# A change to a kernel

A Trainium2 kernel in Tile for eight cores. Each change is traced through the code before it is run; then its result is given, and at the end why.

## The reference

~~~python
import jax, jax.numpy as jnp
from jax import lax
import numpy as np
D_MODEL = 1024
BATCH = 1
SEQ = 512
DEPTH = 1
N_Q_HEADS = 16
N_KV_HEADS = 2
HEAD_DIM = 64
Q_PER_KV = N_Q_HEADS // N_KV_HEADS
WINDOW = 128
BLOCK = 128
ROPE_THETA = 500000.0
ROPE_DIM = HEAD_DIM // 4
ATTN_W = N_Q_HEADS * HEAD_DIM
KV_W = N_KV_HEADS * HEAD_DIM
CONV_CH = D_MODEL
CONV_WIDTH = 31
D_FF = 2816
PLE_DIM = 256
EPS = 1e-6
NEG_INF = -1e30
SPLIT_SIZES = (ATTN_W, KV_W, KV_W, 2 * CONV_CH, 2 * D_MODEL)
D_IN = sum(SPLIT_SIZES)
kernel_name = "hybrid_swa_sink_conformer_conv_macaron_ple"
def rmsnorm(x, g):
    xf = x.astype(jnp.float32)
    y = xf * lax.rsqrt(jnp.mean(xf * xf, axis=-1, keepdims=True) + EPS) * g.astype(jnp.float32)
    return y.astype(x.dtype)
def layernorm(x, g, b):
    xf = x.astype(jnp.float32)
    mu = jnp.mean(xf, axis=-1, keepdims=True)
    xc = xf - mu
    var = jnp.mean(xc * xc, axis=-1, keepdims=True)
    y = xc * lax.rsqrt(var + EPS) * g.astype(jnp.float32) + b.astype(jnp.float32)
    return y.astype(x.dtype)
def swiglu(h, w_gu, w_down):
    g, u = jnp.split(h @ w_gu, 2, axis=-1)
    return (jax.nn.silu(g) * u) @ w_down
def partial_rope(t, cos, sin):
    half = ROPE_DIM // 2
    t1 = t[..., :half]
    t2 = t[..., half:ROPE_DIM]
    rot = jnp.concatenate([t1 * cos - t2 * sin, t2 * cos + t1 * sin], axis=-1)
    return jnp.concatenate([rot.astype(t.dtype), t[..., ROPE_DIM:]], axis=-1)
def rope_tables(seq):
    inv_freq = ROPE_THETA ** (-jnp.arange(0, ROPE_DIM, 2, dtype=jnp.float32) / ROPE_DIM)
    ang = jnp.arange(seq, dtype=jnp.float32)[:, None] * inv_freq[None, :]
    return jnp.cos(ang)[None, :, None, :], jnp.sin(ang)[None, :, None, :]
def sliding_window_attention(q, k, v, sinks):
    B, S = q.shape[0], q.shape[1]
    nb = S // BLOCK
    qb = q.reshape(B, nb, BLOCK, N_KV_HEADS, Q_PER_KV, HEAD_DIM)
    def band(t):
        tb = t.reshape(B, nb, BLOCK, N_KV_HEADS, HEAD_DIM)
        prev = jnp.concatenate([jnp.zeros_like(tb[:, :1]), tb[:, :-1]], axis=1)
        return jnp.concatenate([prev, tb], axis=2)
    kb, vb = band(k), band(v)
    scale = HEAD_DIM ** -0.5
    s = jnp.einsum('bnqhgd,bnkhd->bnhgqk', qb, kb,
                   preferred_element_type=jnp.float32) * scale
    qi = jnp.arange(BLOCK)[:, None]
    kj = jnp.arange(2 * BLOCK)[None, :]
    delta = qi + BLOCK - kj
    kpos = jnp.arange(nb)[:, None, None] * BLOCK + kj[None] - BLOCK
    valid = (delta >= 0) & (delta < WINDOW) & (kpos >= 0)
    s = jnp.where(valid[None, :, None, None], s, NEG_INF)
    sink = sinks.astype(jnp.float32).reshape(N_KV_HEADS, Q_PER_KV)[None, None, :, :, None, None]
    m = jnp.maximum(jnp.max(s, axis=-1, keepdims=True), sink)
    pr = jnp.exp(s - m)
    denom = jnp.sum(pr, axis=-1, keepdims=True) + jnp.exp(sink - m)
    o = jnp.einsum('bnhgqk,bnkhd->bnqhgd', pr / denom, vb.astype(jnp.float32))
    return o.reshape(B, S, ATTN_W).astype(q.dtype)
def causal_depthwise_conv(u, w_dw, b_dw):
    up = jnp.pad(u, ((0, 0), (CONV_WIDTH - 1, 0), (0, 0)))
    y = lax.conv_general_dilated(up, w_dw[:, None, :], window_strides=(1,), padding='VALID',
                                 dimension_numbers=('NWC', 'WIO', 'NWC'),
                                 feature_group_count=CONV_CH)
    return y + b_dw
def setup_float32(seed: int = 0) -> dict:
    key = jax.random.key(0)
    ks = jax.random.split(key, 32)
    def nrm(k, shape, scale):
        return jax.random.normal(k, shape, jnp.float32) * scale
    def gain(k, shape):
        return 1.0 + 0.05 * jax.random.normal(k, shape, jnp.float32)
    L = DEPTH
    return {
        "x": nrm(ks[0], (BATCH, SEQ, D_MODEL), 1.0),
        "p": nrm(ks[1], (DEPTH, BATCH, SEQ, PLE_DIM), 1.0),
        "ffn1_norm": gain(ks[2], (L, D_MODEL)),
        "ffn1_wgu": nrm(ks[3], (L, D_MODEL, 2 * D_FF), D_MODEL ** -0.5),
        "ffn1_wdown": nrm(ks[4], (L, D_FF, D_MODEL), D_FF ** -0.5),
        "mix_norm": gain(ks[5], (L, D_MODEL)),
        "w_in": nrm(ks[6], (L, D_MODEL, D_IN), D_MODEL ** -0.5),
        "q_norm": gain(ks[7], (L, HEAD_DIM)),
        "k_norm": gain(ks[8], (L, HEAD_DIM)),
        "sinks": nrm(ks[9], (L, N_Q_HEADS), 0.5),
        "attn_proj": nrm(ks[10], (L, ATTN_W, D_MODEL), ATTN_W ** -0.5),
        "dw_w": nrm(ks[11], (L, CONV_WIDTH, CONV_CH), CONV_WIDTH ** -0.5),
        "dw_b": nrm(ks[12], (L, CONV_CH), 0.02),
        "conv_ln_g": gain(ks[13], (L, CONV_CH)),
        "conv_ln_b": nrm(ks[14], (L, CONV_CH), 0.02),
        "conv_proj": nrm(ks[15], (L, CONV_CH, D_MODEL), CONV_CH ** -0.5),
        "w_out": nrm(ks[16], (L, D_MODEL, D_MODEL), D_MODEL ** -0.5),
        "ffn2_norm": gain(ks[17], (L, D_MODEL)),
        "ffn2_wgu": nrm(ks[18], (L, D_MODEL, 2 * D_FF), D_MODEL ** -0.5),
        "ffn2_wdown": nrm(ks[19], (L, D_FF, D_MODEL), D_FF ** -0.5),
        "ple_proj": nrm(ks[20], (L, PLE_DIM, D_MODEL), PLE_DIM ** -0.5),
        "ple_norm": gain(ks[21], (L, D_MODEL)),
        "ple_gate_norm": gain(ks[22], (L, D_MODEL)),
        "ple_gate_w": nrm(ks[23], (L, D_MODEL, D_MODEL), D_MODEL ** -0.5),
    }
def reference_float32(x, p, ffn1_norm, ffn1_wgu, ffn1_wdown, mix_norm, w_in, q_norm, k_norm, sinks,
              attn_proj, dw_w, dw_b, conv_ln_g, conv_ln_b, conv_proj, w_out,
              ffn2_norm, ffn2_wgu, ffn2_wdown, ple_proj, ple_norm, ple_gate_norm, ple_gate_w):
    B, S = x.shape[0], x.shape[1]
    cos, sin = rope_tables(S)
    offs = np.cumsum((0,) + SPLIT_SIZES)
    for i in range(DEPTH):
        x = x + 0.5 * swiglu(rmsnorm(x, ffn1_norm[i]), ffn1_wgu[i], ffn1_wdown[i])
        h = rmsnorm(x, mix_norm[i])
        z = h @ w_in[i]
        zq, zk, zv, zc, zg = [z[..., offs[j]:offs[j + 1]] for j in range(len(SPLIT_SIZES))]
        q = rmsnorm(zq.reshape(B, S, N_Q_HEADS, HEAD_DIM), q_norm[i])
        k = rmsnorm(zk.reshape(B, S, N_KV_HEADS, HEAD_DIM), k_norm[i])
        v = zv.reshape(B, S, N_KV_HEADS, HEAD_DIM)
        q = partial_rope(q, cos, sin)
        k = partial_rope(k, cos, sin)
        a = sliding_window_attention(q, k, v, sinks[i]) @ attn_proj[i]
        ca, cb = jnp.split(zc, 2, axis=-1)
        u = ca * jax.nn.sigmoid(cb)
        u = causal_depthwise_conv(u, dw_w[i], dw_b[i])
        c = jax.nn.silu(layernorm(u, conv_ln_g[i], conv_ln_b[i])) @ conv_proj[i]
        ga, gb = jnp.split(zg, 2, axis=-1)
        merged = jax.nn.sigmoid(ga) * a + jax.nn.sigmoid(gb) * c
        x = x + merged @ w_out[i]
        x = x + 0.5 * swiglu(rmsnorm(x, ffn2_norm[i]), ffn2_wgu[i], ffn2_wdown[i])
        e = rmsnorm(p[i] @ ple_proj[i], ple_norm[i])
        gate = jax.nn.sigmoid(rmsnorm(x, ple_gate_norm[i]) @ ple_gate_w[i])
        x = x + gate * e
    return x
_drawn_inputs = setup_float32
def setup_float32(seed=0):
    import zlib
    import numpy as np
    out = dict(_drawn_inputs(seed))
    spreads = {}
    factors = {'ffn1_norm': 2.785,
     'mix_norm': 2.999,
     'q_norm': 8.0,
     'k_norm': 8.0,
     'sinks': 59.437,
     'dw_b': 4.876,
     'conv_ln_g': 3.26,
     'conv_ln_b': 8.0,
     'ffn2_norm': 3.318,
     'ple_gate_norm': 53.808,
     'ple_norm': 8.0}
    for name, (base, spread) in spreads.items():
        noise = np.random.default_rng([zlib.crc32(name.encode()), seed]).standard_normal(out[name].shape)
        drawn = base * np.exp(spread * noise) if base else spread * noise
        out[name] = __import__('jax').numpy.asarray(drawn.astype(out[name].dtype))
    for name, factor in factors.items():
        out[name] = (out[name] * factor).astype(out[name].dtype)
    return out
def setup_inputs():
    return {k: jnp.asarray(v).astype(jnp.bfloat16) for k, v in setup_float32(0).items()}
def reference(**inputs):
    out = reference_float32(**{k: v.astype(jnp.float32) for k, v in inputs.items()})
    return jax.tree.map(lambda v: v.astype(jnp.bfloat16), out)
~~~

## The kernel

This version passes the check below. Parts that the changes do not touch are left out, as marked.

~~~python
import ml_dtypes
import numpy as np
import concourse.bass as bass
from concourse import mybir
BF = mybir.dt.bfloat16
F32 = mybir.dt.float32
FH = mybir.dt.float16
I32 = mybir.dt.int32
AF = mybir.ActivationFunctionType
OP = mybir.AluOpType
AX = mybir.AxisListType
NCORE = 8
S = 512
D = 1024
KB = 8
FF = 2816
FS = FF // NCORE
MB = [128, 128, 96]
NCH = 2
CT = S // NCH
# ... lines 21 to 27 stand in the diff
    return {
        "ffn1_wdown": (None, AW, None),
        "ffn2_wdown": (None, AW, None),
        "dw_w": (None, None, AW),
        "dw_b": (None, AW),
        "sinks": (None, AW),
    }
def _consts():
# ... lines 36 to 43 left out
    ang = np.arange(S, dtype=np.float32)[:, None] * inv[None, :].astype(np.float32)
# ... lines 45 to 47 left out
    rest = np.float32(EPS)
# ... lines 49 to 53 left out
def kernel(tc, ins, outs):
    nc = tc.nc
    out = outs[0]
    V, A, P, T = nc.vector, nc.scalar, nc.gpsimd, nc.tensor
    cb_np, cs_np, eps_np = _consts()
    cb_d = nc.inline_tensor(cb_np, name="cst_b")
    eps_d = nc.inline_tensor(eps_np, name="cst_e")
    cs_d = nc.inline_tensor(cs_np, name="cst_f")
    with (
        tc.sbuf_pool(name="wts", bufs=1) as W,
        tc.sbuf_pool(name="act", bufs=1) as X,
        tc.sbuf_pool(name="tmp", bufs=1) as Y,
        tc.psum_pool(name="pmm", bufs=4) as PM,
        tc.psum_pool(name="psm", bufs=1) as PS,
        tc.psum_pool(name="ptr", bufs=2) as PT,
    ):
        def rx(name, shape, dt=FH):
            return [X.tile(shape, dt, name=f"{name}{h}") for h in range(NCH)]
# ... lines 72 to 75 left out
        r2 = [X.tile([128, NCORE, KB * TS], FH, name="r2_0")]
        r2h = [X.tile([128, NCORE, KB * TS // 2], FH, name=f"r2h{i}") for i in range(2)]
# ... lines 78 to 80 left out
        with tc.collective(replica_groups=[list(range(NCORE))], shared_outs=shared, sems=5 * NCH + 11) as cc:
# ... lines 82 to 86 left out
            def a2a(dst, src):
                exch(dst, src, rearrange="R p S f -> S p R f")
            def ag(dst, src):
                exch(dst, src, repeat="R p f -> S p R f")
            cb = W.tile([128, 640], BF, name="cb")
            cs = W.tile([128, 4, 2, 16], F32, name="cs")
            vecs = W.tile([80, 128], BF, name="vecs")
            g3b = W.tile([128, 3, 64], BF, name="g3b")
# ... lines 95 to 101 stand in the diff
            wd1 = W.tile([128, 3, D], BF, name="wd1")
            wmx = W.tile([128, KB, 768], BF, name="wmx")
            wap = W.tile([128, KB, D], BF, name="wap")
            wcp = W.tile([128, KB, D], BF, name="wcp")
            wou = W.tile([128, KB, D], BF, name="wou")
            wgu2 = wgu1
            wd2 = wd1
            wpp = W.tile([128, 2, D], BF, name="wpp")
            wgt = xw
            warm = W.tile([128, 1], F32, name="warm")
            V.memset(warm[:], 0.0)
            A.activation(warm[:], warm[:], AF.Tanh)
            A.dma_start(out=cb[:, 0:128], in_=cb_d[:, 0:128])
            v1 = W.tile([8, 128], BF, name="v1")
            A.dma_start(out=v1[:], in_=ins["ffn1_norm"][0, :].rearrange("(k p) -> k p", p=128))
            wz = X.tile([128, 128 + S], FH, name="kT")
            V.memset(wz[:], 0.0)
            def warmup(n):
                wp = PT.tile([128, 256], F32, name="wp", tag="tr")
                for _ in range(n):
                    T.matmul(wp[:], wz[:, 0:128], wz[:, 0:256], start=True, stop=True)
            warmup(NWARM)
            sy = nc.sync
            xr = ins["x"][0].rearrange("(t p) f -> p t f", p=128)
            for t in range(2):
                sy.dma_start(out=xs[:, t, :], in_=xr[:, t, :])
# ... lines 128 to 130 left out
            for nm, n in (("dw_b", 1), ("mix_norm", 8), ("ffn2_norm", 8), ("ple_gate_norm", 8),
                          ("ple_norm", 8), ("conv_ln_g", 8), ("conv_ln_b", 8)):
                P.dma_start(out=vecs[nrow:nrow + n, :], in_=ins[nm][0, :].rearrange("(k p) -> k p", p=128))
                vrow[nm] = nrow
                nrow += n
            vec_rows = nrow
            dww = W.tile([31, 128], BF, name="dww")
# ... lines 138 to 146 stand in the diff
                                      mybir.DependencyInfo(mybir.DependencyClass.Sync, mybir.DependencyReason.DATA),
                                      reason="load after exchange")
            def load_gu(wt, src, after=None):
                v = src[0].rearrange("(k p) f -> p k f", p=128)
                for o in range(2):
                    for half in range(2):
                        hold(sy.dma_start(
# ... lines 154 to 162 left out
            load_gu(wgu1, ins["ffn1_wgu"])
            for t in range(2, 4):
                sy.dma_start(out=xs[:, t, :], in_=xr[:, t, :])
            load_dn(wd1, ins["ffn1_wdown"])
            for h in range(NCH):
                sy.dma_start(out=xo[h * TS:(h + 1) * TS, :], in_=ins["x"][0, bass.ds(pid * TS + h * CT, TS), :])
                sy.dma_start(out=pown[h * TS:(h + 1) * TS, :], in_=ins["p"][0, 0, bass.ds(pid * TS + h * CT, TS), :])
            vin = ins["w_in"][0].rearrange("(k p) f -> p k f", p=128)
            pk = pid // 4
            load_sq(wpp, ins["ple_proj"], (0,))
            def load_mx(parts, after=None):
                for c0, src0, n in parts:
                    hold(sy.dma_start(out=wmx[:, :, c0:c0 + n], in_=vin[:, :, bass.ds(src0, n)]), after)
            load_mx([(0, pid * 128, 128), (128, pk * 64 + 1024, 64), (192, pk * 64 + 1152, 64), (256, pid * 128 + 1280, 128)])
            late_mx = [(384, pid * 128 + 2304, 128), (512, pid * 256 + 3328, 256)]
            ident = cb[:, 0:128]
            mask = cb[:, 128:384]
            mask0 = cb[:, 384:640]
# ... lines 181 to 192 stand in the diff
            diag = W.tile([128, NPE[0], 128], BF, name="diag")
            def consts2():
                vt_p = PT.tile([128, 2, 128], BF, name="vt_p", tag="tr")
                T.transpose(vt_p[:, 0, 0:vec_rows], vecs[0:vec_rows, :], ident[0:vec_rows, 0:vec_rows])
                T.transpose(vt_p[:, 1, 0:31], dww[:], ident[0:31, 0:31])
                V.tensor_copy(vt[:], vt_p[:, 0, 0:vec_rows])
                V.tensor_scalar(wdv[:], vt_p[:, 1, 0:31], 0.5, None, OP.mult)
                V.tensor_copy(wdf[:], wdv[:])
                for j0 in range(0, NPE[0], 8):
                    j1 = min(NPE[0], j0 + 8)
                    P.tensor_tensor(
                        diag[:, j0:j1, :],
                        ident.unsqueeze(1).to_broadcast([128, j1 - j0, 128]),
                        wdv[:, j0:j1].unsqueeze(2).to_broadcast([128, j1 - j0, 128]), OP.mult)
            idf4 = W.tile([128, 128], FH, name="idf4")
            lnb = W.tile([128, 8], FH, name="lnb")
            gq = W.tile([128, 8], F32, name="gq")
            def vec(nm):
                return vt[:, vrow[nm]:vrow[nm] + 8]
# ... lines 212 to 215 left out
            g3 = W.tile([128, 3, 64], F32, name="g3")
            def consts3():
                V.tensor_scalar(idf4[:], identh[:], 4.0, None, OP.mult)
                V.tensor_copy(lnb[:], vec("conv_ln_b"))
                V.tensor_scalar(gq[:], vec("ple_gate_norm"), 0.25, None, OP.mult)
                V.tensor_copy(snf[:], snk[:].unsqueeze(2).to_broadcast([128, 2, 2]))
# ... lines 222 to 239 stand in the diff
                t = Y.tile([128, n], F32, name="tt", tag="tt" + tag)
                out = y if out is None else out
                return out, [
                    lambda: V.tensor_scalar(y[:].bitcast(I32), ms.bitcast(I32), -0.5, float(0x5F3759DF), OP.mult, OP.add),
                    lambda: V.tensor_tensor(a[:], y[:], y[:], OP.mult),
                    lambda: V.tensor_tensor(t[:], a[:], ms, OP.mult),
                    lambda: V.tensor_scalar(a[:], t[:], 0.37524651, -1.25158828, OP.mult, OP.add),
                    lambda: V.tensor_tensor(a[:], a[:], t[:], OP.mult),
                    lambda: V.scalar_tensor_tensor(out[:], a[:], 1.87634259, y[:], OP.add, OP.mult)]
            def rsq(ms, n, tag, fill=(), out=None):
                out, ops = rsq_ops(ms, n, tag, out)
                fill = list(fill)
                for i, f in enumerate(ops):
                    f()
                    for g in fill[i:i + 1] if i < 4 else fill[i:] if i == 4 else ():
                        g()
                return out
            def addeps(ss, n, scale, tag):
                ms = Y.tile([128, n], F32, name="ms", tag="ms" + tag)
                V.tensor_scalar(ms[:], ss, scale, EPS, OP.mult, OP.add)
                return ms[:]
            def sumsq(sq, n, tag="sm"):
                pn = (PT if tag == "tr" else PS).tile([128, n], F32, name="pn", tag=tag)
                T.matmul(pn[:], onef[:], epsf[:, 0:n], start=True, stop=False)
                for k in range(KB):
                    T.matmul(pn[:], ones[:], sq[:, k, :], start=False, stop=(k == KB - 1))
                return pn[:]
            class Norm:
                def __init__(self, xT, nm, n):
                    self.xT, self.nm, self.n = xT, nm, n
                def sq(self, xg=None, eng=None, act=True):
                    n = self.n
                    self.q = Y.tile([128, KB, n], BF, name="sq", tag=f"sq{n}", bufs=2 if n == TS else 1)
                    if act == "V":
                        V.tensor_tensor(self.q[:], self.xT, self.xT, OP.mult)
                    elif act:
                        A.activation(self.q[:], self.xT, AF.Square)
                    if xg is None:
                        xg = Y.tile([128, KB, n], F32, name="xg", tag="k2" if n != TS else "k1", bufs=4 if n != TS else 5)
                    self.xg = xg
                    (eng or P).tensor_tensor(xg[:], self.xT, bc(vec(self.nm), n), OP.mult)
# ... lines 281 to 284 left out
                def rs_ops(self):
                    self.r, ops = rsq_ops(self.pn, self.n, f"r{self.n}")
                    self.rb = self.r[:].unsqueeze(1).to_broadcast([128, KB, self.n])
                    return ops
                def rs(self, fill=()):
                    self.r = rsq(self.pn, self.n, f"r{self.n}", fill)
                    self.rb = self.r[:].unsqueeze(1).to_broadcast([128, KB, self.n])
                    return self
                def out(self, outt):
                    return V.tensor_tensor(outt, self.xg[:], self.rb, OP.mult)
                def send(self, dst):
                    hs = Y.tile([128, KB * TS], FH, name="hs", tag="hs")
                    i = self.out(hs[:].rearrange("p (t k) -> p k t", k=KB))
                    ag(dst, hs)
                    return i
                def send2(self, dsts):
                    for c, dst in enumerate(dsts):
                        hs = Y.tile([128, KB * TS // 2], FH, name="hs", tag=f"hs{c}")
                        V.tensor_tensor(hs[:].rearrange("p (t k) -> p k t", k=4), self.xg[:, 4 * c:4 * c + 4], self.rb[:, 4 * c:4 * c + 4], OP.mult)
# ... lines 304 to 338 stand in the diff
                    T.transpose(pt[:, k, :], xo[:, 128 * k:128 * k + 128], ident[0:NCH * TS, 0:NCH * TS])
                A.copy(xres[:].rearrange("p h k t -> p k h t"), pt[:].rearrange("p k (h t) -> p k h t", h=NCH))
            ats = {}
# ... lines 342 to 348 stand in the diff
                pgs = []
                th = Y.tile([128, CT], F32, name="th", tag="th", bufs=3)
                for o in range(2):
                    pgs.append(PM.tile([128, CT], F32, name="pg", tag="mm"))
                    for k in range(KB):
                        c = o * FS + i * 128
                        mm = T.matmul(pgs[o][0:m, :], wgu[:, k, c:c + m], rhs(k), start=(k == 0), stop=(k == KB - 1))
                        firsts.setdefault(key, mm)
# ... lines 357 to 365 stand in the diff
                    return post
                for f in post:
                    f()
            def parts_of(pds, mm, mid=None):
                (a0, _), (b0, _) = pds[0], pds[1]
                for f in (a0, b0):
                    mm(f, (0, 1))
                if mid is not None:
                    mid()
# ... lines 375 to 378 left out
            def down(key, wd, rcv, mid=None):
                at = ats[key]
                snd = Y.tile([128, NCORE, KB * TS], FH, name="snd", tag="snd", bufs=2)
                sv = snd[:].rearrange("p r (f t) -> p f r t", t=TS)
                pd = {}
                def mm(f, ks):
                    b = f // 2
                    if b not in pd:
                        pd[b] = PM.tile([128, 2, CT], F32, name="pd", tag="mm")
                    for i in ks:
                        T.matmul(pd[b][:, f % 2, :], wd[0:MB[i], i, f * 128:f * 128 + 128], at[0:MB[i], i, :],
                                 start=(i == 0), stop=(i == 2))
                for f in parts_of([(f, f + 2) for f in range(0, KB, 2)], mm, mid):
                    src = pd[f // 2][:].rearrange("p j (r t) -> p j r t", t=TS)
                    if f == KB - 2:
                        V.tensor_copy(sv[:, f, :, :], src[:, 0])
                        last = A.copy(sv[:, f + 1, :, :], src[:, 1])
                    elif f % 4 == 0:
                        V.tensor_copy(sv[:, f:f + 2, :, :], src)
                    else:
                        A.copy(sv[:, f:f + 2, :, :], src)
                a2a(rcv, snd)
                return last
            def down_half(key, wd, rcv, hb):
                at = ats[key]
                snd = Y.tile([128, NCORE, KB * HT], FH, name="sndh", tag="snd", bufs=2)
# ... lines 405 to 407 left out
                def mm(f, ks):
# ... lines 409 to 411 left out
                    for i in ks:
                        T.matmul(pd[f0][:, f - f0, :], wd[0:MB[i], i, 128 * f:128 * f + 128],
                                 at[0:MB[i], i, :].rearrange("p (r t) -> p r t", t=TS)[:, :, HT * hb:HT * hb + HT],
# ... lines 415 to 417 left out
                for f0 in parts_of(pds, mm):
                    if f0 == 0:
                        ev(0, 4, A.copy)
                def fin():
                    ev(4, 6, V.tensor_copy)
                    ev(6, 8, A.copy)
                    a2a(rcv, snd)
                return fin
            def folds(rcv, h, eng=V):
                t1 = Y.tile([128, 4, KB * TS], FH, name="t1", tag="k2", bufs=4)
                t2 = Y.tile([128, 2, KB * TS], FH, name="t2", tag="k1", bufs=5)
                t3 = Y.tile([128, KB * TS], F32, name="t3", tag="k1", bufs=5)
                xv = xres[:, h].rearrange("p k t -> p (k t)")
                return [lambda: eng.tensor_tensor(t1[:], rcv[:, 0:4, :], rcv[:, 4:8, :], OP.add),
                        lambda: V.tensor_tensor(t2[:], t1[:, 0:2, :], t1[:, 2:4, :], OP.add),
                        lambda: V.tensor_tensor(t3[:], t2[:, 0, :], t2[:, 1, :], OP.add),
                        lambda: V.scalar_tensor_tensor(xv, t3[:], 0.25, xv, OP.mult, OP.add)]
            def fold(rcv, h):
                return [f() for f in folds(rcv, h)][0]
            def tail_fold(h):
                d = st[h]
                nrm = d["fn"] = Norm(None, "ple_gate_norm", TS)
                nrm.q = Y.tile([128, KB, TS], BF, name="sq", tag=f"sq{TS}", bufs=2)
# ... lines 441 to 443 left out
                for hb, k0, k1 in parts:
                    pf = (PM if hb else PS).tile([128, k1 - k0, HT], F32, name="pf", tag="mm" if hb else "pc")
                    pfs.append(pf)
                    T.matmul(pf[:], idf4[:], d["xr"][:, k0:k1, HT * hb:HT * hb + HT], start=True, stop=False)
                    if hb == 0:
                        yield
                for pf, (hb, k0, k1) in zip(pfs, parts):
                    rv = r2h[hb][:].rearrange("p r (k t) -> p r k t", t=HT)
                    for r in range(NCORE):
                        T.matmul(pf[:], identh[:], rv[:, r, k0:k1, :], start=False, stop=(r == NCORE - 1))
                    V.tensor_tensor(nrm.xg[:, k0:k1, HT * hb:HT * hb + HT], pf[:], bc(gq[:, k0:k1], HT), OP.mult)
                    A.activation(nrm.q[:, k0:k1, HT * hb:HT * hb + HT], pf[:], AF.Square, scale=0.25)
# ... lines 456 to 459 left out
                xh = d["xh"] = Y.tile([128, KB, TS], FH, name="xh", tag="sT")
                yield [lambda pf=pf, hb=hb, k0=k0, k1=k1: V.tensor_scalar(xh[:, k0:k1, HT * hb:HT * hb + HT], pf[:], 0.25, None, OP.mult)
                       for pf, (hb, k0, k1) in zip(pfs, parts)]
# ... lines 463 to 465 left out
            def mixA0(h):
                gv = agv(g1[h])
                ms_ = Y.tile([128, NCORE, 4 * TS], BF, name="msn", tag="k2", bufs=4)
                st[h].update(gv=gv, ms=ms_, mv=ms_[:].rearrange("p r (s t) -> p s r t", t=TS))
                pq = PM.tile([128, 2, CT], F32, name="pq", tag="mm")
                for t in range(2):
                    for k in range(KB):
                        mm_ = T.matmul(pq[:, t, :], gv[:, k, 128 * t:128 * t + 128], wmx[:, k, 0:256],
# ... lines 474 to 477 left out
            def mixA1(h):
                pq = st[h]["pq"]
                sq = Y.tile([128, 2, 192], F32, name="sqq", tag="sqq")
                A.activation(sq[:], pq[:, :, 0:192], AF.Square)
                A.copy(vs[:, 1 + 2 * h:3 + 2 * h, :], pq[:, :, 192:256])
                ss = Y.tile([128, 6], F32, name="ssq", tag="ssq")
                zn = Y.tile([128, 2, 3, 64], F32, name="zn", tag="zn")
                st[h].update(zn=zn, ss=ss)
                return [lambda: V.tensor_reduce(ss[:].rearrange("p (a b) -> p a b", a=2), sq[:].rearrange("p a (b d) -> p a b d", d=64), AX.X, OP.add),
                        lambda: V.tensor_tensor(zn[:].rearrange("p a b d -> p a (b d)"), pq[:, :, 0:192],
                                                g3[:].rearrange("p b d -> p (b d)").unsqueeze(1).to_broadcast([128, 2, 192]), OP.mult)]
            def mixR(h):
                ms = addeps(st[h]["ss"][:], 6, 1.0 / 64, "q")
                st[h]["rs"], ops = rsq_ops(ms, 6, "q")
                return ops
            def mixB(h):
                zn, rs = st[h]["zn"], st[h]["rs"]
                zf = zn[:].rearrange("p a b d -> p (a b) d")
                qk = Y.tile([128, 2, 3, 64], FH, name="qk", tag="k1", bufs=5)
# ... lines 497 to 499 left out
                rb = Y.tile([128, 2, 3, 16], F32, name="rb", tag="rb")
                cst = cs[:, 2 * h:2 * h + 2]
                def f_add():
                    V.tensor_tensor(qk[:, :, :, 0:16], ra[:], rb[:], OP.add)
# ... lines 504 to 506 left out
                fs = [lambda: V.tensor_tensor(zr[:].rearrange("p a b d -> p (a b) d"), zf[:, :, 0:16],
# ... lines 508 to 521 left out
            def mixU1(h):
                pu = st[h]["pu"]
                th = Y.tile([128, CT], F32, name="thu", tag="th", bufs=3)
# ... lines 525 to 532 left out
            def mixT(h):
                qk = st[h]["qk"]
                pt = PT.tile([128, 4, 128], FH, name="pqk", tag="tr")
# ... lines 536 to 543 left out
            def mixS(h, mid=None):
                mx = Y.tile([128, 2, 2], F32, name="mx", tag="mx")
                nm = Y.tile([128, 2, 2], F32, name="nm", tag="nm")
                es = Y.tile([128, 2, 2], F32, name="es", tag="es")
                ls = Y.tile([128, 2, 2], F32, name="ls", tag="ls")
                pr = Y.tile([128, 4, 256], BF, name="pr", tag="k2", bufs=4)
# ... lines 550 to 599 left out
            def mixP1(h, hd):
                d = st[h]
                ls, es = d["ls"], d["es"]
                if hd == 0:
                    d["rd"] = Y.tile([128, 2, 2], F32, name="rd", tag="rd")
                    d["dg"] = Y.tile([128, 4, 128], FH, name="dg", tag="k1", bufs=5)
                rd, dg = d["rd"], d["dg"]
# ... lines 607 to 611 left out
            def mixP2a(h, hd):
                d = st[h]
                pr, dg = d["pr"], d["dg"]
# ... lines 615 to 617 left out
                for i in range(2):
                    for b in range(2):
                        T.matmul(pp[:, 2 * i + b, :], pr[:, 2 * hd + i, 128 * b:128 * b + 128], dg[:, 2 * hd + i, :], start=True, stop=True)
            def mixP2b(h, hd):
                o, pp = st[h]["pT"][:, 4 * hd:4 * hd + 4, :], st[h]["pp", hd]
                if hd == 0 or h == 1:
                    A.copy(o, pp[:])
                else:
                    A.copy(o[:, 0:2], pp[:, 0:2, :])
                    V.tensor_copy(o[:, 2:4], pp[:, 2:4, :])
            def mixP3a(h, eng, mid=None):
                pT, mv, ms_ = st[h]["pT"], st[h]["mv"], st[h]["ms"]
                po = PT.tile([128, CT], F32, name="po", tag="tr")
                for hd in range(2):
                    if hd and mid is not None:
                        mid()
                    for n in range(2):
                        for b in range(2):
                            T.matmul(po[64 * hd:64 * hd + 64, 128 * n:128 * n + 128], vs[:, 2 * h + n + b, :],
                                     pT[:, 2 * (2 * hd + n) + b, :], start=(b == 0), stop=(b == 1))
                return lambda: eng(mv[:, 0, :, :], po[:].rearrange("p (r t) -> p r t", t=TS))
            def mixP3b(h):
                a2a(mr[h], st[h]["ms"])
            def sqmm(ps, w, rhs, fs=range(KB)):
                for f in fs:
                    for k in range(KB):
                        T.matmul(ps[:, f, :], w[:, k, 128 * f:128 * f + 128], rhs(k), start=(k == 0), stop=(k == KB - 1))
            def g4(ap):
                return ap.rearrange("p (r o) t -> p r o t", o=2)
            def postA(h):
# ... lines 648 to 650 left out
                for k in range(KB):
                    mm = T.matmul(pn[:], rmean[:], m[:, k, 1, :], start=(k == 0), stop=(k == KB - 1))
                mu = Y.tile([128, TS], FH, name="mu", tag="mu")
                yc = Y.tile([128, KB, TS], FH, name="yc", tag="k1", bufs=5)
                sq = Y.tile([128, KB, TS], BF, name="sqy", tag="sqy")
                yg = Y.tile([128, KB, TS], FH, name="yg", tag="k1", bufs=5)
                d.update(sq=sq, yg=yg)
                def f2():
                    V.tensor_tensor(yc[:], m[:, :, 1, :], mu[:].unsqueeze(1).to_broadcast([128, KB, TS]), OP.subtract)
                    A.activation(sq[:], yc[:], AF.Square)
                    P.tensor_tensor(yg[:], yc[:], bc(vec("conv_ln_g"), TS), OP.mult)
                return mm, [lambda: V.tensor_copy(mu[:], pn[:]), f2]
            def postB(h):
# ... lines 664 to 668 left out
                m1 = d["m1"] = Y.tile([128, KB, TS], BF, name="m1", tag="m1")
                return lambda: V.scalar_tensor_tensor(g4(m1[:]), d["m"][:, 0:4, 2:4, :], 1.0, g4(d["pa"][:]), OP.add, OP.mult)
            def postM(h):
                st[h]["pv"] = sumsq(st[h]["sq"], TS)
            def postV(h, fill=(), tail=None):
                d = st[h]
                yg = d["yg"]
                rs = rsq(d["pv"], TS, f"r{TS}", fill, Y.tile([128, TS], FH, name="rsv", tag="rsv"))
                V.tensor_tensor(yg[:], yg[:], rs[:].unsqueeze(1).to_broadcast([128, KB, TS]), OP.mult)
                V.tensor_tensor(yg[:], yg[:], bc(lnb[:], TS), OP.add)
                th = Y.tile([128, KB, TS], F32, name="thy", tag="k1", bufs=5)
                A.activation(th[:], yg[:], AF.Tanh, scale=0.5)
# ... lines 681 to 683 left out
                V.scalar_tensor_tensor(sT[:], th[:], 1.0, yg[:], OP.add, OP.mult)
            def postC(h):
# ... lines 686 to 688 left out
                m2 = Y.tile([128, KB, TS], F32, name="m2", tag="k1", bufs=5)
                V.scalar_tensor_tensor(g4(m2[:]), d["m"][:, 4:8, 2:4, :], 1.0, g4(pcv[:]), OP.add, OP.mult)
                mg = d["mg"] = Y.tile([128, KB, TS], BF, name="mg", tag="mg")
                V.scalar_tensor_tensor(mg[:], m2[:], 0.5, d["m1"][:], OP.mult, OP.add)
            def postX(h):
                px = PM.tile([128, KB, TS], F32, name="px", tag="mm")
                sqmm(px, wou, lambda k: st[h]["mg"][:, k, :])
                return lambda: V.scalar_tensor_tensor(xres[:, h], px[:], 0.5, xres[:, h], OP.mult, OP.add)
            eT = X.tile([128, KB, NCH * TS], F32, name="eT")
            pl = {}
            def ple1():
                n = NCH * TS
                pt = PT.tile([128, 2, n], BF, name="ptp", tag="tr")
                for k in range(2):
                    T.transpose(pt[:, k, :], pown[:, 128 * k:128 * k + 128], ident[0:n, 0:n])
                pl["t"] = Y.tile([128, 2, n], BF, name="pTt", tag="pTt")
                V.tensor_copy(pl["t"][:], pt[:])
            def ple2():
                n = NCH * TS
                pe = PM.tile([128, KB, n], F32, name="pe", tag="mm")
                for f in range(KB):
                    for k in range(2):
                        T.matmul(pe[:, f, :], wpp[:, k, 128 * f:128 * f + 128], pl["t"][:, k, :], start=(k == 0), stop=(k == 1))
                er = pl["er"] = X.tile([128, KB, n], F32, name="er", tag="xoer")
                A.copy(er[:], pe[:])
                pl["n"] = Norm(er[:], "ple_norm", n)
            def ple3():
                n = pl["n"].rs()
                V.scalar_tensor_tensor(eT[:], n.xg[:], 0.5, n.rb, OP.mult, OP.mult)
# ... lines 718 to 721 left out
            def finM(h):
                d = st[h]
                d["pgg"] = []
                for c in range(2):
                    pg = PM.tile([128, 4, TS], F32, name="pgg", tag="mm")
                    for f in range(4):
                        for k in range(KB):
                            T.matmul(pg[:, f, :], wgt[:, k, 512 * c + 128 * f:512 * c + 128 * f + 128], d["fn"].xg[:, k, :],
                                     start=(k == 0), stop=(k == KB - 1))
                    d["pgg"].append(pg)
            def finB(h, c):
                d = st[h]
                rb = d["fn"].r[:].unsqueeze(1).to_broadcast([128, 4, TS])
                zf = Y.tile([128, 4, TS], F32, name="zgf", tag="zgf", bufs=2)
                z = Y.tile([128, 4, TS], FH, name="zg", tag="zg", bufs=2)
                V.tensor_tensor(zf[:], d["pgg"][c][:], rb, OP.mult)
                yield
                A.activation(zf[:], zf[:], AF.Tanh, scale=0.5)
                yield
                V.scalar_tensor_tensor(z[:], zf[:], 1.0, eT[:, 4 * c:4 * c + 4, TS * h:TS * h + TS], OP.add, OP.mult)
                d["ot", c] = z
            def finC(h, c):
                d = st[h]
                ot, xh, p0 = d["ot", c], d["xh"], 64 * c
                pt = PT.tile([128, 2, 128], F32, name="ptf", tag="tr")
                for k in range(4):
                    q = p0 + TS * (k // 2)
                    T.matmul(pt[q:q + TS, k % 2, :], xh[:, 4 * c + k, :], identh[:], start=True, stop=False, tile_position=(0, q))
                    T.matmul(pt[q:q + TS, k % 2, :], ot[:, k, :], identh[:], start=False, stop=True, tile_position=(0, q))
                fs = Y.tile([128, 256], BF, name="fs", tag="fs", bufs=2)
                d["fs", c] = fs
                eng = A.copy if c == 0 else V.tensor_copy
                return lambda: eng(fs[p0:p0 + 64, :], pt[p0:p0 + 64, :, :].rearrange("p a b -> p (a b)"))
            def finE(h, a, b):
                ag(frt[h][a:b, :, :], st[h]["fs", a // 64][a:b, :])
            def finD(h, a, eng):
                col = 8 * a
                eng.dma_start(out=out[0, CT * h:CT * h + CT, col:col + 256].rearrange("(r t) f -> t r f", t=TS),
                              in_=frt[h][a:a + TS, :, :])
            def xn(h):
                return lambda k: xnT[:, k, CT * h:CT * h + CT]
# ... lines 763 to 783 stand in the diff
                load_sq(wap, ins["attn_proj"], (0,), i)
                consts3()
                gu1(1, 0)
                ple1()
                fold(r1[0], 0)
                d1 = gu1(1, 1, defer=True)
                n0 = Norm(xres[:, 0], "mix_norm", TS)
                n0.sq()
                for f in d1:
                    f()
                d = gu1(1, 2, mid=n0.mm, defer=True)
                n0.rs([nop, d[0], nop, nop, d[1]])
                i = n0.send(g1[0])
                load_sq(wap, ins["attn_proj"], (2,), i)
# ... lines 798 to 804 stand in the diff
                mixU(0, 0)
                mixU(0, 1)
                ssq, zn = mixA1(0)
                u1 = mixU1(0)
                fl[0]()
                ssq()
# ... lines 811 to 813 left out
                run(R[1:])
# ... lines 815 to 818 left out
                run(fb[2:])
                run(fl[1:3])
# ... lines 821 to 831 left out
                s0, s1, r = sf(0), sf(1), n1.rs_ops()
                s0[0]()
                s0[1]()
                r[0]()
                s0[2]()
                s1[0]()
                r[1]()
                s1[1]()
                r[2]()
                s1[2]()
# ... lines 842 to 847 left out
                run(p[2:])
# ... lines 849 to 853 left out
                run(mixP1(0, 1))
# ... lines 855 to 858 left out
                load_sq(wou, ins["w_out"], (0, 2, 4, 6), i)
                load_gu(wgu1, ins["ffn2_wgu"], i)
                load_dn(wd1, ins["ffn2_wdown"], i)
# ... lines 862 to 865 left out
                run(fp)
# ... lines 867 to 869 left out
                run(R[0:2])
                m1 = postB(0)
# ... lines 872 to 875 left out
                postV(0, [R[2], R[3], R[4], R[5], lambda: (fb[0](), fb[1]())], lambda: run(fb[2:]))
# ... lines 877 to 881 left out
                m1()
# ... lines 883 to 887 left out
                run(sf(0))
                run(sf(1))
# ... lines 890 to 892 left out
                run(mixP1(1, 0))
# ... lines 894 to 899 left out
                n2.rs(mixP1(1, 1))
# ... lines 901 to 909 left out
                A.activation(pl["n"].q[:], pl["n"].xT, AF.Square)
                g2v = [[g[h][:].rearrange("p r (t k) -> p k (r t)", k=4) for g in g2] for h in range(NCH)]
                gu2 = lambda h, i, **kw: gu(("b", h), wgu1, lambda k: g2v[h][k // 4][:, k % 4, :], i, **kw)
                d = gu2(0, 0, defer=True)
# ... lines 914 to 919 left out
                load_sq(wgt, ins["ple_gate_w"], (0, 2, 4, 6), first_of("b", 0))
                gu2(0, 1)
                box = []
                d = gu2(0, 2, mids={(0, 3): lambda: postC(1), (1, 3): lambda: box.append(postX(1))}, defer=True)
                d[0]()
                box[0]()
                n2 = Norm(xres[:, 1], "ffn2_norm", TS).sq()
                d[1]()
                down(("b", 0), wd1, r2[0], lambda: (n2.mm(), n2.rs(), n2.send2([g[1] for g in g2])))
                pl["n"].mm("tr")
# ... lines 930 to 933 left out
                finS(0, P)
                gu2(1, 2)
                st[0]["fn"].mm()
                xh = st[0]["xh"] = Y.tile([128, KB, TS], FH, name="xh", tag="m1")
                P.tensor_copy(xh[:], xres[:, 0])
                st[1]["xr"] = Y.tile([128, KB, TS], FH, name="xr", tag="mg")
                P.tensor_copy(st[1]["xr"][:], xres[:, 1])
                down_half(("b", 1), wd1, r2h[0], 0)()
                fin = down_half(("b", 1), wd1, r2h[1], 1)
# ... lines 943 to 982 left out
~~~

## The check

Each version is built for the chip and then run in the instruction-level simulator with its race detector on. The run must end, and the outputs must be finite and agree with the reference within bounds. A version can fail by a data race, a semaphore race, a deadlock, NaN or inf, wrong values, a read of memory that it has not written, or a refusal by the build. The simulator fills memory that was never written with NaN and refuses most reads of bytes that still belong to an earlier tile. Tile gives a tile its slot at its first write; tiles of one tag take their slots in the order in which the code first writes them, while other ready work may be reordered; a deadlock over slots is found when the kernel is built.

## Change 1, to the kernel above

~~~diff
--- before.py
+++ after.py
@@ -21,7 +21,7 @@
 TS = CT // NCORE
 HT = TS // 2
 EPS = 1e-6
-NWARM = 16
+NWARM = 10
 NPE = (26, 23)
 AW = ("core_a", "core_b", "hbm")
 def input_shard_spec():
@@ -95,7 +95,8 @@
             snk = W.tile([128, 2], BF, name="snk")
             xw = X.tile([128, KB, D], BF, name="xw")
             xs = xw[:, 0:4, :]
-            xnT = xw[:, 4:8, :].rearrange("p a (b s) -> p (a b) s", s=S).bitcast(FH)
+            xnB = xw[:, 4:8, :].rearrange("p a (b s) -> p (a b) s", s=S)
+            xnT = xnB.bitcast(FH)
             xo = X.tile([NCH * TS, D], BF, name="xo", tag="xoer")
             pown = X.tile([NCH * TS, 256], BF, name="pown")
             wgu1 = W.tile([128, KB, 2 * FS], BF, name="wgu1")
@@ -138,9 +139,6 @@
             P.dma_start(out=dww[:], in_=ins["dw_w"][0, :, :])
             P.dma_start(out=cb[:, 128:640], in_=cb_d[:, 128:640])
             P.dma_start(out=cs[:].rearrange("p a b c -> p (a b c)"), in_=cs_d[:, :])
-            for i, nm in enumerate(("q_norm", "q_norm", "k_norm")):
-                P.dma_start(out=g3b[:, i, :], in_=ins[nm][0, :].partition_broadcast(128))
-            P.dma_start(out=snk[:], in_=ins["sinks"][0, :].partition_broadcast(128))
             def hold(dma, ins_after):
                 if ins_after is not None:
                     tc.add_manual_dep(dma.ins, ins_after.ins.name,
@@ -181,12 +179,20 @@
             identh = W.tile([128, 128], FH, name="identh")
             V.tensor_copy(identh[:], ident)
             ones = W.tile([128, 128], BF, name="ones")
-            P.memset(ones[:], 1.0 / D)
+            V.memset(ones[:], 1.0 / D)
             rmean = ones
             onef = W.tile([3, 128], BF, name="onef")
-            P.memset(onef[:], 1.0)
             epsf = W.tile([3, 64], BF, name="epsf")
-            P.dma_start(out=epsf[:], in_=eps_d[:, :])
+            qT = X.tile([128, 2, 2, 128], FH, name="qT")
+            def consts1a():
+                for i, nm in enumerate(("q_norm", "q_norm", "k_norm")):
+                    P.dma_start(out=g3b[:, i, :], in_=ins[nm][0, :].partition_broadcast(128))
+            def consts1b():
+                P.dma_start(out=snk[:], in_=ins["sinks"][0, :].partition_broadcast(128))
+                P.dma_start(out=epsf[:], in_=eps_d[:, :])
+            def consts1c():
+                P.memset(onef[:], 1.0)
+                P.memset(qT[:], 0.0)
             vt = W.tile([128, vec_rows], F32, name="vt")
             wdv = W.tile([128, 31], BF, name="wdv")
             wdf = W.tile([128, 31], F32, name="wdf")
@@ -222,18 +228,16 @@
                 V.tensor_scalar(nsnf[:], snf[:], -1.0, None, OP.mult)
                 V.tensor_scalar(g3[:, 0:2, :], g3b[:, 0:2, :], 0.125, None, OP.mult)
                 V.tensor_copy(g3[:, 2, :], g3b[:, 2, :])
-            v1p = PT.tile([128, 8], BF, name="v1p", tag="tr")
-            T.transpose(v1p[:], v1[:], ident[0:8, 0:8])
             vt1 = W.tile([128, 8], F32, name="vt1")
-            V.tensor_copy(vt1[:], v1p[:])
-            warmup(12)
+            def consts0():
+                v1p = PT.tile([128, 8], BF, name="v1p", tag="tr")
+                T.transpose(v1p[:], v1[:], ident[0:8, 0:8])
+                V.tensor_copy(vt1[:], v1p[:])
             ub = X.tile([128, 30 + S], BF, name="ub")
             V.memset(ub[:, 0:30], 0.0)
             vs = X.tile([128, 5, 64], BF, name="vs")
             V.memset(vs[:, 0, :], 0.0)
             kT = wz
-            qT = X.tile([128, 2, 2, 128], FH, name="qT")
-            P.memset(qT[:], 0.0)
             def rsq_ops(ms, n, tag, out=None):
                 y = Y.tile([128, n], F32, name="yy", tag="yy" + tag)
                 a = Y.tile([128, n], F32, name="aa", tag="aa" + tag)
@@ -304,35 +308,46 @@
                         ag(dst, hs)
             xres = X.tile([128, NCH, KB, TS], F32, name="xres")
             xnd = {}
-            def prepN(h, fill=()):
+            def prepS(h):
                 ss = Y.tile([128, 4], F32, name="ss", tag="ss")
                 V.memset(ss[:, 2:3], 0.0)
                 jk = [Y.tile([128, D], BF, name="jk", tag="k2", bufs=4) for _ in range(2)]
                 sc = 1.0 / 32.0
-                A.activation(jk[0][:], xs[:, 2 * h, :], AF.Square, scale=sc, accum_out=ss[:, 0:1])
                 x1 = xs[:, 2 * h + 1, :]
-                V.scalar_tensor_tensor(jk[1][:, 0:544], x1[:, 0:544], 1.0 / D, x1[:, 0:544], OP.mult, OP.mult, accum_out=ss[:, 1:2])
-                A.activation(jk[1][:, 544:D], x1[:, 544:D], AF.Square, scale=sc, accum_out=ss[:, 3:4])
-                ms = Y.tile([128, 2], F32, name="ms", tag="msp")
-                V.scalar_tensor_tensor(ms[:], ss[:, 0:2], EPS, ss[:, 2:4], OP.add, OP.add)
-                rs = rsq(ms[:], 2, "p", fill)
-                for i in range(2):
-                    dg = Y.tile([128, 128], FH, name="dgx", tag="dgx", bufs=2)
-                    V.tensor_scalar(dg[:], identh[:], rs[:, i:i + 1], None, OP.mult)
-                    xnd[2 * h + i] = dg
-            def prepT(t):
-                o = xnT[:, :, 128 * t:128 * t + 128]
+                def second():
+                    V.scalar_tensor_tensor(jk[1][:, 0:544], x1[:, 0:544], 1.0 / D, x1[:, 0:544], OP.mult, OP.mult, accum_out=ss[:, 1:2])
+                    A.activation(jk[1][:, 544:D], x1[:, 544:D], AF.Square, scale=sc, accum_out=ss[:, 3:4])
+                def fin(fill=()):
+                    ms = Y.tile([128, 2], F32, name="ms", tag="msp")
+                    V.scalar_tensor_tensor(ms[:], ss[:, 0:2], EPS, ss[:, 2:4], OP.add, OP.add)
+                    rs = rsq(ms[:], 2, "p", fill)
+                    for i in range(2):
+                        dg = Y.tile([128, 128], FH, name="dgx", tag="dgx", bufs=2)
+                        V.tensor_scalar(dg[:], identh[:], rs[:, i:i + 1], None, OP.mult)
+                        xnd[2 * h + i] = dg
+                return [lambda: A.activation(jk[0][:], xs[:, 2 * h, :], AF.Square, scale=sc, accum_out=ss[:, 0:1]), second, fin]
+            def prepM(t, dg):
                 pts = []
                 for j in range(2):
                     pt = PM.tile([128, 4, 128], F32, name="pt", tag="mm")
                     for k in range(4):
-                        T.matmul(pt[:, k, :], xs[:, t, 512 * j + 128 * k:512 * j + 128 * k + 128], xnd[t][:], start=True, stop=True)
+                        T.matmul(pt[:, k, :], xs[:, t, 512 * j + 128 * k:512 * j + 128 * k + 128], dg, start=True, stop=True)
                     pts.append(pt)
+                return pts
+            def prepE(t, pts, xt):
+                o = xt[:, :, 128 * t:128 * t + 128]
                 V.tensor_tensor(o[:, 0:4], pts[0][:], bc(vt1[:, 0:4], 128), OP.mult)
                 last = 3 if t % 2 == 0 else 4
                 for k in range(last):
                     A.activation(o[:, 4 + k], pts[1][:, k], AF.Copy, scale=vt1[:, 4 + k:5 + k])
                 return lambda: V.tensor_scalar(o[:, 7], pts[1][:, 3], vt1[:, 7:8], None, OP.mult)
+            def prepR():
+                pr = PT.tile([128, 2, 128], F32, name="prb", tag="tr")
+                for t in range(2):
+                    T.matmul(pr[:, t, :], ones[:], xnd[t][:], start=True, stop=True)
+                rb0 = Y.tile([128, CT], F32, name="rb0", tag="k1", bufs=5)
+                A.activation(rb0[:], pr[:].rearrange("p t q -> p (t q)"), AF.Copy, scale=float(D))
+                xnd["rb"] = rb0
             def prep_own():
                 pt = PT.tile([128, KB, NCH * TS], BF, name="pto", tag="tr")
                 for k in range(KB):
@@ -342,7 +357,7 @@
             firsts = {}
             def first_of(*key):
                 return firsts[key]
-            def gu(key, wgu, rhs, i, mid=None, defer=False, mids={}):
+            def gu(key, wgu, rhs, i, mid=None, defer=False, mids={}, raw=False):
                 if i == 0:
                     ats[key] = Y.tile([128, 3, CT], FH, name="at", tag="at", bufs=2)
                 at, m = ats[key], MB[i]
@@ -357,9 +372,17 @@
                         if (o, k) in mids:
                             mids[o, k]()
                     if o == 0:
-                        A.activation(th[0:m, :], pgs[0][0:m, :], AF.Tanh, scale=0.5)
+                        if not raw:
+                            A.activation(th[0:m, :], pgs[0][0:m, :], AF.Tanh, scale=0.5)
                         if mid is not None:
                             mid()
+                if raw:
+                    ap = Y.tile([128, CT], F32, name="ap", tag="k1", bufs=5)
+                    return [lambda: V.tensor_tensor(ap[0:m, :], pgs[0][0:m, :], xnd["rb"][0:m, :], OP.mult),
+                            lambda: A.activation(th[0:m, :], ap[0:m, :], AF.Tanh, scale=0.5),
+                            lambda: V.scalar_tensor_tensor(th[0:m, :], th[0:m, :], 1.0, ap[0:m, :], OP.add, OP.mult),
+                            lambda: P.tensor_tensor(th[0:m, :], th[0:m, :], xnd["rb"][0:m, :], OP.mult),
+                            lambda: V.tensor_tensor(at[0:m, i, :], th[0:m, :], pgs[1][0:m, :], OP.mult)]
                 post = [lambda: V.scalar_tensor_tensor(th[0:m, :], th[0:m, :], 1.0, pgs[0][0:m, :], OP.add, OP.mult),
                         lambda: V.tensor_tensor(at[0:m, i, :], th[0:m, :], pgs[1][0:m, :], OP.mult)]
                 if defer:
@@ -763,21 +786,42 @@
             ET = mybir.EngineType
             with tc.manual_schedule():
                 gu1 = lambda h, i, **kw: gu(("a", h), wgu1, xn(h), i, **kw)
-                prepN(0)
-                f = prepT(0)
-                prepT(1)
+                nop = lambda: None
+                run = lambda fs: [f() for f in fs]
+                s0 = prepS(0)
+                s0[0]()
+                m0 = prepM(0, ident)
+                consts0()
+                m1 = prepM(1, ident)
+                warmup(14)
+                f = prepE(0, m0, xnT)
+                s0[1]()
+                prepE(1, m1, xnT)
                 f()
-                warmup(8)
-                nop = lambda: None
-                gu1(0, 0)
-                box = []
-                prepN(1, [lambda: (box.append(gu1(0, 1, defer=True)), box[0][0]())])
-                box[0][1]()
-                f2 = []
-                gu1(0, 2, mid=lambda: f2.append(prepT(2)))
+                s0[2]()
+                d0 = gu1(0, 0, mid=prepR, raw=True)
+                d1 = gu1(0, 1, raw=True)
+                run(d0[0:4])
+                s1 = prepS(1)
+                s1[0]()
+                run(d1[0:2])
+                d0[4]()
+                s1[1]()
+                consts1a()
+                run(d1[2:4])
+                d2 = gu1(0, 2, raw=True)
+                consts1b()
+                d1[4]()
+                run(d2[0:2])
+                s1[2]([nop, d2[2], d2[3]])
+                consts1c()
                 consts2()
-                prepT(3)
-                f2[0]()
+                m2 = prepM(2, xnd[2][:])
+                f = prepE(2, m2, xnT)
+                d2[4]()
+                m3 = prepM(3, xnd[3][:])
+                prepE(3, m3, xnT)
+                f()
                 prep_own()
                 i = down(("a", 0), wd1, r1[0])
                 load_mx(late_mx, i)
@@ -798,7 +842,6 @@
                 i = down(("a", 1), wd1, r1[1])
                 load_sq(wap, ins["attn_proj"], (4, 6), i)
                 load_sq(wcp, ins["conv_proj"], (0, 2, 4, 6), i)
-                run = lambda fs: [f() for f in fs]
                 fl = folds(r1[1], 1, P)
                 ple2()
                 mixA0(0)
~~~

### Trace

1. Hunks in order.
- `NWARM` goes from 16 to 10.
- `xnB` names the bf16 view; `xnT = xnB.bitcast(FH)` covers the same bytes.
- The `g3b`, `snk` and `epsf` loads move into `consts1a/1b`; the `onef` and `qT` memsets move into `consts1c`. The `ones` memset goes from P to V. `qT` is created earlier.
- The `v1p` transpose moves into `consts0`; `warmup(12)` goes.
- `prepN/prepT` become `prepS` (three closures), `prepM` (tag `mm`), `prepE`, and the new `prepR` (tag `tr`; `rb0` in `k1`).
- `gu` gains `raw`, with a new `ap` in tag `k1`.
- The opening schedule is rewritten; `run` and `nop` are defined earlier.

2. Algebra of half 0. `prepM(0, ident)` computes `xs_slice.T @ ident`, plain x transposed, and `prepE` multiplies by `vt1`, so `xnT` holds x·g without the row scale. Is that scale restored exactly once per factor? With G and U the raw products and r the row scale, `ap = G*rb`, `th = tanh(0.5*ap)`, `th = (th+1)*ap`, `th = th*rb`, `at = th*U`. That is (tanh(Gr/2)+1)·Gr·Ur. The old path gave the same from normalised operands. x·g is of order 10, far from the fp16 limit. Half 1 still passes `xnd[2][:]` and `xnd[3][:]`, and `gu1(1, …)` is not raw. The values agree.

3. `prepR`. `T.matmul(pr[:, t, :], ones[:], xnd[t][:])` sums a diagonal against 1/1024, giving r_q/1024 on each partition; `scale=float(D)` makes it r_q. Column t·128+q matches `xnT[:, :, 128*t + q]`. The tile is 2·128·4 = 1024 bytes, inside one bank. Both matmuls have `start=True` there: does the second destroy the first? The Trainium skill's PSUM page says `first_mm` clears bits, not data, and nothing accumulates here. Operands are bf16 by fp16, the mix used by `xs` against `xnd`. This closes.

4. Who writes `xnd[0]`, `xnd[1]` before `prepR`? `s0[2]()` precedes `gu1(0, 0, mid=prepR, raw=True)`, and `fin` fills both. Its `ss`: column 2 by the memset, column 0 by `s0[0]()`, columns 1 and 3 by `s0[1]()`. All four precede `s0[2]()`. For half 1 `prepS(1)` follows `s0[2]()`, so the single `ss` slot is free; `s1[0]`, `s1[1]`, `s1[2]` come in order. `dgx` has two slots; the half 1 pair waits on `prepR`'s matmuls, issued earlier. No unwritten column.

5. `rb` before its reads: `xnd["rb"] = rb0` is set inside `gu1(0,0)`, and the raw closures look it up later, from `run(d0[0:4])`. For i=2, m=96, `[0:96]` is used throughout, and `down` reads `at[0:MB[i], …]`. Good.

6. PSUM tag `mm`, four slots.
- m0 takes two, m1 two.
- `gu1(0,0)` needs two free slots, and m0's pair is done with by then: `prepE(0)` reads them except column 7, read by `f()`, which is issued before `gu1`.
- `gu1(0,1)` needs two more, and m1's are done with by then: for t=1 `last` is 4, so `prepE(1)` reads all and its unused return leaves nothing undone.
- `gu1(0,2)` needs two free slots, and `gu1(0,0)`'s pair is done with by then: `d0[0]` and `d0[4]` are both earlier.
- `prepM(2)` needs two free slots, and `gu1(0,1)`'s are done with by then: `d1[0]`, then `d1[4]()`, the latter right after `consts1b()`, both earlier.
- `prepM(3)` needs two free slots, and `gu1(0,2)`'s are done with by then: `d2[0]`, then `d2[4]()` immediately before it.
- `f()` for t=2 precedes `prep_own` and `down`.
Does any slot wait point forward in the code? None does, so no cycle.

7. Tag `tr`, two slots: warmup, `v1p`, warmup, `prb`, `vt_p`, `pto`. Each is consumed before the second successor: `v1p` by the `vt1` copy, `prb` by the ACT copy, `vt_p` by the `consts2` copies. Closed.

8. SBUF tags. `k1` has five slots: `rb0`, then `ap` for i=0,1,2, four live at most. Each is 256·4 = 1024 bytes, equal to `t3` and to the TS-wide `xg` (8·32·4), so the tag does not grow. `fold` adds t2 and t3 only after `d2` is finished. `th` has three slots for three raw tiles, first written in order `d0[1]`, `d1[1]`, `d2[1]`; the next is `gu1(1,0)`. `at`'s first write is `d0[4]`. `k2` has four slots and four `jk`. Fine.

9. Closures in order. d0: 0–3 then 4. d1: 0–1, 2–3, 4. d2: 0–1, then `s1[2]([nop, d2[2], d2[3]])`, then 4. In `rsq`, `fill[i:i+1]` for i=0,1,2 runs all three entries, so none is dropped. d2[3] is before d2[4]. Complete.

10. Deferred constants. `onef` and `epsf` are first read in `sumsq`, through `n0.mm` in `gu1(1, 2, …)`; `consts1b/1c` come before `gu1(1, 0)`. `g3b` and `snk` are read in `consts3()`, after `down(("a", 0))`; both loads are earlier. `qT` serves the later attention part, whose lines are partly omitted; its memset precedes all of the mix stages. `vt1` is filled by `consts0()` before `prepE(0)`. `identh` and `ones` are written before the schedule. Could a rebound name break a closure? `run` and `nop` hold the same functions; `box` is recreated before its later use; `s0`, `s1`, `d1`, `m1` are rebound only after their first use. Closed.

11. Engine legality. The GpSimd multiply reads `th` and `rb`, both SBUF, so the ban on PSUM access for that engine does not bite. The VectorE operations take one PSUM input each (`pgs[0]` or `pgs[1]`), as the skill's PSUM page requires. The tanh reads SBUF. The in-place multiply maps each element to itself. `vt1` scales are `[128,1]` as before.

12. Aliasing in `xw`: `xs` is rows 0–3 and `xnT` rows 4–7, disjoint. `prepE(2)` writes columns 256–383 while half 0 reads 0–255. Renaming the view changes no address, and Tile orders overlapping accesses. No collective or semaphore line is touched.

13. Weighing: no fault found. The riskiest new access is `gu1(0,2)` reusing banks of tag `mm`; it is closed because `d0[0]`, `d1[0]` and `d0[4]()` are issued before `d2 = gu1(0, 2, raw=True)`, and it needs only two free slots. The remaining risk lies in omitted lines. The forecast is a pass.

Verdict before the run: it passes the check (chance of passing: 89 in 100).

### Result

The version passed the check.

## Why change 1 passed

A near version gave wrong values:

~~~text
AssertionError: relative error 2.465488e-02 > 2e-2
assert 0.024654884226257775 < 0.02
~~~

From that version to this one:

~~~diff
--- before.py
+++ after.py
@@ -783,5 +783,5 @@
                               in_=frt[h][a:a + TS, :, :])
             def xn(h):
-                return lambda k: (xnT if h else xnB)[:, k, CT * h:CT * h + CT]
+                return lambda k: xnT[:, k, CT * h:CT * h + CT]
             ET = mybir.EngineType
             with tc.manual_schedule():
@@ -795,7 +795,7 @@
                 m1 = prepM(1, ident)
                 warmup(14)
-                f = prepE(0, m0, xnB)
+                f = prepE(0, m0, xnT)
                 s0[1]()
-                prepE(1, m1, xnB)
+                prepE(1, m1, xnT)
                 f()
                 s0[2]()
~~~

The easiest place to break was the storage of half 0's activations. After the change they are x·g without the row scale, held for the `gu1` matmuls in the half of `xw` that can be viewed two ways: `xnB` (bf16) or `xnT = xnB.bitcast(FH)` (fp16), same bytes. `prepE(0, m0, xnT)`, `prepE(1, m1, xnT)` and `xnT[:, k, CT * h:CT * h + CT]` keep writer and reader on fp16.

The near version differs only there. It wrote and read half 0 consistently through `xnB`, so no bits were misread; the product with `vt1` was simply rounded to 8 significant bits instead of 11, at most about 2^-8 relative against 2^-11. Its run ended with finite values and `2.465488e-02 > 2e-2`, a rounding excess over the bound. The deciding rule is that bound, from the message; the two view types come from the code.

Deferring the scale itself is sound: `xnd["rb"]` multiplies the gate before tanh, and the result once more for the up product. fp16 has the range, since x·g is of order 10. The earlier kernel likewise stored half 0 through `xnT`. How much of the 2e-2 bound the passing version uses is not printed.

On a chip. No chip run of this version is shown, and a pass in the simulator leaves that open.

The trace in hindsight. The forecast was right. Steps 2 and 6 decided it: the scale is applied once to each factor, and every `mm` slot is released by an earlier line. Step 11 is loose: it gives every VectorE operation one PSUM input, while the third raw closure, which forms (th+1)*ap, reads only SBUF; the limit of one still holds. The gap is in step 2: "far from the fp16 limit" tests range only, and "The values agree" is algebra; the rounding of x·g to the stored type, the one thing the near version failed on, was never weighed, although step 1 had listed `xnB`. Step 13 therefore names a bank reuse as the riskiest access, which no run singles out. Step 10 rests on left-out lines for the body of `n0.mm` and for the later use of `qT`. The pass settles those doubts, and the slot orders of steps 6 to 8, for the checker.

To carry over. When a change stores an activation before its normalisation and a buffer has both a bf16 and an fp16 view, check which view the writer and the reader use, and weigh its rounding against the error bound as well as its range.
